# A change to a kernel

A Trainium2 kernel in Tile. Each change is traced through the code before it is run; then its result is given, and at the end why.

## The inputs

From the reference program:

~~~python
D_MODEL = 1024
BATCH = 1
SEQ = 256
DEPTH = 2
CHUNK = 64
EPS = 1e-6
POOL_WINDOWS = (2, 4, 8, 16)
POOL_GROUP = D_MODEL // 4
POOL_WIDTH = 4 * POOL_GROUP
SGU_LEN = 128
SGU_HEAD_DIM = 128
SGU_WIDTH = D_MODEL
SGU_HEADS = SGU_WIDTH // SGU_HEAD_DIM
GLA_HEADS = 4
GLA_KW = D_MODEL // 2
GLA_VW = D_MODEL
GLA_DK = GLA_KW // GLA_HEADS
GLA_DV = GLA_VW // GLA_HEADS
GLA_RANK = 16
GLA_TAU = 16.0
SB_HEAD_DIM = 128
SB_WIDTH = D_MODEL
SB_HEADS = SB_WIDTH // SB_HEAD_DIM
SB_QBLOCK = 128
EVEN_SIZES = (POOL_WIDTH, SGU_WIDTH, SGU_WIDTH, POOL_WIDTH + SGU_WIDTH)
ODD_SIZES = (GLA_KW, GLA_KW, GLA_VW, GLA_RANK, SB_WIDTH, SB_WIDTH, SB_WIDTH, GLA_VW + SB_WIDTH)
EVEN_IN = sum(EVEN_SIZES)
ODD_IN = sum(ODD_SIZES)
EVEN_MIX = POOL_WIDTH + SGU_WIDTH
ODD_MIX = GLA_VW + SB_WIDTH
N_EVEN = (DEPTH + 1) // 2
N_ODD = DEPTH // 2
DEPTH_2 = 1
MIX_WIDTH = D_MODEL
D_CONV = MIX_WIDTH // 2
D_SSM = MIX_WIDTH - D_CONV
CONV_HEAD_DIM = 64
CONV_HEADS = D_CONV // CONV_HEAD_DIM
def setup_inputs(seed=0):
    out = dict(first_inputs(seed))
    for name, value in second_inputs(seed + 1).items():
        if name != "x":
            out[name + "_2"] = value
    return out
def setup_inputs(seed=0):
    import zlib
    import numpy as np
    out = dict(_drawn_inputs(seed))
    spreads = {}
    factors = {'pool_scale': 4.191,
     'sgu_norm_g': 8.0,
     'sgu_b': 3.499,
     'gla_gate_b': 8.0,
     'gla_norm_g': 8.0,
     'ffn1_norm_2': 7.069,
     'lambda_re_2': 64.0,
     'lambda_im_2': 22.832,
     'log_dt_2': 26.8,
     'ssm_b_re_2': 32.608,
     'ssm_b_im_2': 33.008,
     'ssm_c_re_2': 34.808,
     'ssm_c_im_2': 32.248,
     'glu_b_2': 28.426,
     'out_norm_conv_2': 27.477,
     'out_norm_ssm_2': 24.925,
     'ffn2_norm_2': 8.0}
    for name, (base, spread) in spreads.items():
        noise = np.random.default_rng([zlib.crc32(name.encode()), seed]).standard_normal(out[name].shape)
        drawn = base * np.exp(spread * noise) if base else spread * noise
        out[name] = __import__('jax').numpy.asarray(drawn.astype(out[name].dtype))
    for name, factor in factors.items():
        out[name] = (out[name] * factor).astype(out[name].dtype)
    return out
~~~

## The kernel

This version passes the check below. Parts that the changes do not touch are left out, as marked.

~~~python
import math
from collections import deque
from contextlib import ExitStack
from itertools import chain
import numpy as np
import concourse.bass as bass
import concourse.tile as tile
from concourse import mybir
from concourse._compat import with_exitstack
F32 = mybir.dt.float32
F32R = mybir.dt.float32r
U32 = mybir.dt.uint32
# ... lines 13 to 16 left out
D = 1024
T = 256
# ... lines 19 to 24 left out
for _n, _w in (
    ("c", 8), ("cond", 8),
    ("ada0_sc", 8), ("ada0_sh", 8), ("g0", 8),
# ... lines 28 to 34 left out
    ("sg", 1), ("nsg", 1), ("one", 1), ("mhalf", 2),
# ... lines 36 to 50 left out
def host_arrays(i):
# ... lines 52 to 54 left out
    a["x"] = i["x"].reshape(2, 128, D)
    w = i["even_in_w"][0]
    a["we"] = _units_in(np.concatenate([w[:, 2048:3072], w[:, 0:2048], w[:, 3072:]], 1))
# ... lines 58 to 60 left out
    s = w[:, 2064:5136].reshape(D, 3, 2, 512)
# ... lines 62 to 66 left out
    for n in ("1", "2"):
        wg = i[f"ffn{n}_w_gate_2"][0].reshape(D, NFF, 1, 256)
        wu = i[f"ffn{n}_w_up_2"][0].reshape(D, NFF, 1, 256)
        a[f"wf{n}"] = _units_in(np.concatenate([wg, wu], 2).reshape(D, 2 * DFF))
# ... lines 71 to 75 left out
    ada = i["ada_w"].reshape(2, D, 3, D)
    wm = i["w_mod_2"][0].reshape(D, 9, D)
# ... lines 78 to 80 left out
    ab = i["ada_b"].reshape(2, 3, D)
    bm = i["b_mod_2"][0].reshape(9, D)
    two = lambda v: np.concatenate([v.T, v.T], 0)
    val = {
        "c": _col(i["c"][0]), "cond": _col(i["cond_2"][0]),
        "ada0_sc": _col(ab[0, 1]), "ada0_sh": _col(ab[0, 0]), "g0": _col(i["norm_g"][0]),
# ... lines 87 to 100 left out
        "one": np.ones((128, 1), f), "mhalf": np.full((128, 2), -0.5, f),
    }
    a["cols"] = np.ascontiguousarray(np.concatenate([val[n].astype(f, copy=False) for n in COLS], 1))
    a["rows"] = np.stack([
        i["sgu_b"][0].reshape(D), i["final_g"], i["final_norm_2"]])
# ... lines 106 to 113 left out
    cst = [np.eye(128), np.ones((128, 128)), r[:, None] > r[None, :], sw, r[:, None] < r[None, :],
           (r[:, None] <= r[None, :]) & (r[:, None] // 64 == r[None, :] // 64),
           np.tile(np.arange(T) % 64 != 0, (128, 1))]
    a["cst"] = np.ascontiguousarray(np.concatenate([np.asarray(m, f) for m in cst], 1))
    t = np.arange(T)
    pt = np.zeros((4, T, T), f)
    for g, wd in enumerate(WINDOWS):
# ... lines 121 to 128 left out
def build(ctx, tc, I, out, dbg=None):
# ... lines 130 to 145 left out
    V, A, P, PE = nc.vector, nc.scalar, nc.gpsimd, nc.tensor
    ctx.enter_context(tc.manual_schedule())
    big = lambda shape, name: bigp.tile(shape, F32, tag="big", name=name)
    t2 = lambda shape, name: tp.tile(shape, F32, tag="t2", name=name)
    aux = lambda shape, name: paux.tile(shape, F32, tag="aux", name=name)
    bank = lambda shape, name: pacc.tile(shape, F32, tag="acc", name=name)
# ... lines 152 to 154 left out
    nc.sync.dma_start(cols, I["cols"])
    col = lambda n, j=None, w=1: (
        cols[:, COLS[n][0]:COLS[n][0] + COLS[n][1]] if j is None else cols[:, COLS[n][0] + j:COLS[n][0] + j + w])
    x = [xp.tile([128, D], F32, name=f"x{t}") for t in range(2)]
    cst = cp.tile([128, 6 * 128 + T], F32, name="cst")
    ident, ones, tri, swap, strict, glam = (cst[:, 128 * j:128 * j + 128] for j in range(6))
    cstart = cst[:, 768:768 + T]
# ... lines 162 to 164 left out
    c1, c2 = sil[:, 0:8], sil[:, 8:16]
    def row(n):
        r = bcp.tile([128, D], F32, tag="bc", name=f"row_{n}", bufs=1)
        j = ROWS.index(n)
        nc.sync.dma_start(r, I["rows"][j:j + 1, :].to_broadcast([128, D]))
# ... lines 170 to 189 left out
    after = clock.after
# ... lines 191 to 195 left out
    def silu(dst, src):
        A.activation(dst, src, AF.Silu)
        table[0] = None
    def split(dst_hi, dst_lo, src):
        A.activation(dst_hi, src, AF.Copy)
        V.tensor_tensor(dst_lo, src, dst_hi.bitcast(F32), ALU.subtract)
    class Stream:
# ... lines 203 to 206 left out
        def add(self, kind, src, use=None):
            self.items.append((kind, src, use))
        def load(self):
            while self.loaded < len(self.items) and len(self.raws) + self.held < self.RAW:
                src = self.items[self.loaded][1]
                raw = rawp.tile([128, 2048], F32, tag="raw", name="raw")
                if callable(src):
                    src(raw)
                else:
                    nc.sync.dma_start(raw, src)
                self.raws.append(raw)
                self.loaded += 1
        def one(self, defer=None):
            self.load()
            kind, _, use = self.items[self.at]
            self.at += 1
            raw = self.raws.popleft()
            if kind == "w":
                hi = hp.tile([128, 2048], F32R, tag="hi", name="hi")
                lo = hp.tile([128, 2048], F32R, tag="lo", name="lo")
                A.activation(hi, raw, AF.Copy)
                rest = lambda: V.tensor_tensor(lo, raw, hi.bitcast(F32), ALU.subtract)
                if defer is None:
                    rest()
                else:
                    defer.append(rest)
                    self.held += 1
                self.ready.append((hi, lo))
                self.live += 1
            elif kind == "f":
                self.ready.append(raw)
                self.held += 1
            else:
                use(raw)
            self.load()
        def tick(self, n, mods=True, defer=None):
            while n and self.at < len(self.items):
# ... lines 244 to 246 left out
                kind = self.items[self.at][0]
                if kind == "w" and self.live >= self.LIVE or kind == "f" and self.held >= self.RAW or (
                        kind == "m" and not mods):
                    return
                n -= kind != "f"
                self.one(defer)
        def take(self, n):
            while len(self.ready) < n:
                self.one()
            return [self.ready.popleft() for _ in range(n)]
# ... lines 257 to 261 left out
    S = Stream()
    def block(release=0, units=1, mods=True):
        S.done(release)
        clock.run()
        if mods:
            next(side[0], None)
        S.tick(units, mods)
        clock.n += 1
    side = [iter(())]
    mods, ssm = {}, {}
# ... lines 272 to 274 left out
            pending.popleft()()
    def mod(kind, b, cv, bias, name, g=None, half=False):
        st = {}
        def use(u):
            def run(raw):
                if u == 0:
                    settle(1)
                    st["acc"] = accp.tile([128, D], F32, tag="acc", name="macc")
                acc = st["acc"]
                for jj in range(2):
                    j = 2 * u + jj
                    src = raw[:, jj * D:(jj + 1) * D]
                    if j == 0:
                        A.activation(acc, src, AF.Copy, scale=cv[:, 0:1])
                    else:
                        V.scalar_tensor_tensor(acc, src, cv[:, j:j + 1], acc, ALU.mult, ALU.add)
                if u == 3:
                    pending.append(final)
                    after(4, lambda: settle(0 if pending and pending[0] is final else 1))
            return run
        def final():
            acc = st["acc"]
            if kind == "gate":
                G = bcp.tile([128, D], F32, tag="gate", name=f"G_{name}")
                for h in range(2):
                    c = slice(h * 512, h * 512 + 512)
                    ps = aux([128, 512], "pgate")
                    PE.matmul(ps, lhsT=ones, rhs=acc[:, c], start=True, stop=False)
                    for k in range(4):
                        PE.matmul(ps[:, k * 128:k * 128 + 128], lhsT=col(bias, 4 * h + k).to_broadcast([128, 128]),
                                  rhs=ident, start=False, stop=k == 3)
                    A.activation(G[:, c], ps, AF.Copy, scale=0.5 if half else 1.0)
                mods["G_" + name] = G
                return
            ps = aux([128, 8], "pcol")
            for k in range(8):
                PE.matmul(ps[:, k:k + 1], lhsT=acc[:, k * 128:(k + 1) * 128], rhs=ones[:, 0:1], start=True, stop=True)
            v = cp.tile([128, 8], F32, name=f"{kind}_{name}")
            mods[f"{kind}_{name}"] = v
            V.tensor_tensor(v, ps, col(bias), ALU.add)
            if kind == "S":
                V.scalar_tensor_tensor(v, v, 1.0, col(g), ALU.add, ALU.mult)
        return [("m", I["mod"][b, u], use(u)) for u in range(4)]
    def weave(ws, ms=(), *spans):
        at, k = [[] for _ in ws], 0
        for lo, hi, n in spans:
            for j in range(n):
                at[lo + (hi - lo) * j // n].append(ms[k])
                k += 1
        assert k == len(ms)
        for w, others in zip(ws, at):
            for it in others:
                S.add(*it)
            S.add(*w)
    def load_ssm(raw, n, h):
        nc.sync.dma_start(raw, ssm[n][h])
    W = lambda arr, us: [("w", arr[u], None) for u in us]
    chunk_units = lambda arr, cs: W(arr, [2 * c + h for c in cs for h in range(2)])
    first = {}
    def first_mod(kind, b, n):
# ... lines 335 to 367 stand in the diff
        ins, outs = ([chunk_units(w, [c + j]) for j in order] for w, c in ((win, c0), (wout, 0)))
        return ins[0] + ins[1] + outs[0] + ins[2] + outs[1] + ins[3] + outs[2] + outs[3]
    def ffn_order(wi, wd):
        o = chunk_units(wi, [0, 1])
        for c in range(2, NFF):
            o += chunk_units(wi, [c]) + W(wd, [c - 2])
        return o + W(wd, [NFF - 2, NFF - 1])
    weave([("f", I["poolw"][0], None)] + chunk_units(I["we"], range(EARLY, 6)) + gate_order(I["we"], 6, I["weo"], EG),
          mod("S", 3, c1, "ada1_sc", "o", g="g1") + mod("H", 4, c1, "ada1_sh", "o")
          + mod("gate", 2, c1, "ada0_g", "e") + mod("S", 6, c2, "m_sc1", "f1", g="n_f1"), (0, 16, 12), (16, 23, 4))
    weave(chunk_units(I["wo"], range(10)) + gate_order(I["wo"], 10, I["woo"], OG),
          mod("H", 7, c2, "m_sh1", "f1")
          + mod("gate", 5, c1, "ada1_g", "o") + mod("gate", 8, c2, "m_g1", "f1", half=True)
          + mod("S", 9, c2, "m_sc2", "m", g="n_mix") + mod("H", 10, c2, "m_sh2", "m"), (6, 30, 20))
    weave(ffn_order(I["wf1"], I["wd1"]), mod("gate", 11, c2, "m_g2", "m")
          + mod("S", 12, c2, "m_sc3", "f2", g="n_f2") + mod("H", 13, c2, "m_sh3", "f2"), (6, 27, 12))
    weave(chunk_units(I["wm"], range(3)))
    for n, then in (("dW", chunk_units(I["wm"], [3])), ("dV", [])):
        for h in range(2):
            S.add("f", lambda raw, n=n, h=h: load_ssm(raw, n, h))
        weave(then)
    weave(W(I["glu"], [0]) + W(I["wmo"], range(4)))
    weave(ffn_order(I["wf2"], I["wd2"]), mod("gate", 14, c2, "m_g3", "f2", half=True), (6, 27, 4))
    wg = cp.tile([128, 8, 16], F32, name="wglr")
    wgh, wgl = (cp.tile([128, 8, 16], F32R, name=n) for n in ("wglrh", "wglrl"))
    def rstd_of(ss):
        w, parts = ss.shape[1], ss.shape[2]
        ms = sp.tile([128, w], F32, tag="ms", name="ms")
        if parts == 2:
            P.tensor_scalar(ms, ss[:, :, 0], ss[:, 0, 1:2], EPS, ALU.add, ALU.add)
        else:
            P.tensor_scalar(ms, ss[:, :, 0], EPS, None, ALU.add)
        r = sp.tile([128, w], F32, tag="rstd", name="rstd")
        P.tensor_tensor(r, ms, cols[:, COLS["mhalf"][0]:COLS["mhalf"][0] + w], ALU.pow)
        return r
    def sumsq(src, ss, n=D):
        junk = tp.tile([128, D], F32, tag="xn", name="junk", bufs=1)
        A.activation(junk[:, 0:src.shape[-1]], src, AF.Square, scale=1.0 / math.isqrt(n), accum_out=ss)
    def new_ss(w=1, parts=1):
        return sp.tile([128, w, parts], F32, tag=f"ss{w}{parts}", name="ss")
    def norm_a(t, ss):
        r = rstd_of(ss)
        xn = tp.tile([128, D], F32, tag="xn", name="xn", bufs=1)
        V.tensor_scalar(xn, x[t], r, None, ALU.mult)
        return xn
    def norm_b(xn, alloc=None):
        ps = [(alloc or aux)([128, 4, 128], "pT") for _ in range(2)]
        for k in range(8):
            PE.transpose(ps[k // 4][:, k % 4, :], xn[:, k * 128:(k + 1) * 128], ident)
        return ps
    def norm_c(t, ps, name):
        Sc, H = mods["S_" + name], mods["H_" + name]
        hs = [t2([128, 4, 128], "hT") for _ in range(2)]
        for k in range(4):
            A.activation(hs[0][:, k, :], ps[0][:, k, :], AF.Identity, scale=Sc[:, k:k + 1], bias=H[:, k:k + 1])
            V.tensor_scalar(hs[1][:, k, :], ps[1][:, k, :], Sc[:, 4 + k:5 + k], H[:, 4 + k:5 + k], ALU.mult, ALU.add)
        for hf in range(2):
            split(xh[:, hf * 4:hf * 4 + 4, tslice(t)], xl[:, hf * 4:hf * 4 + 4, tslice(t)], hs[hf])
    def mm3(ps, ah, al, bh, bl, start, stop):
        PE.matmul(ps, lhsT=ah, rhs=bh, start=start, stop=False)
        PE.matmul(ps, lhsT=ah, rhs=bl, start=False, stop=False)
        PE.matmul(ps, lhsT=al, rhs=bh, start=False, stop=stop)
    def tok(us, t, wait=False, mid=None, mods=True, steps=None):
        ps = mmt([128, 512], "ptok")
        ks = [(k, us[k // 4], slice((k % 4) * 512, (k % 4) * 512 + 512)) for k in range(8)]
        if wait:
            for k, (hi, _), c in ks:
                PE.matmul(ps, lhsT=xh[:, k, tslice(t)], rhs=hi[:, c], start=k == 0, stop=False)
                PE.matmul(ps, lhsT=xl[:, k, tslice(t)], rhs=hi[:, c], start=False, stop=False)
            for k, (_, lo), c in ks:
                PE.matmul(ps, lhsT=xh[:, k, tslice(t)], rhs=lo[:, c], start=False, stop=k == 7)
        else:
            for k, (hi, lo), c in ks:
# ... lines 441 to 444 left out
                if k == 4 and mid is None and steps is None:
                    S.done(t)
                    S.tick(1, mods)
                mm3(ps, xh[:, k, tslice(t)], xl[:, k, tslice(t)], hi[:, c], lo[:, c], k == 0, k == 7)
        return ps
    class Chan:
        def __init__(self, us, q, wait=False):
            self.ps = mmt([128, 2, T], "pchan")
            self.todo = deque()
            for j in range(2):
                three = [[], [], []]
                for k in range(8):
# ... lines 457 to 459 left out
                    for n, (a, b) in enumerate(((hi[:, c], xh), (hi[:, c], xl), (lo[:, c], xh))):
# ... lines 461 to 465 left out
                self.todo += [(j, a, b, n == 0, n == 23) for n, (j, a, b) in enumerate(order)]
        def run(self, n=16):
            for _ in range(min(3 * n, len(self.todo))):
# ... lines 469 to 476 left out
    def first_two(post, mid=None):
# ... lines 478 to 483 left out
        for j in range(2):
            post(j, 1, tok(us[j], 1, mods=j == 1 or mid is None))
# ... lines 486 to 496 left out
    class Out:
        def __init__(self):
            self.acc = [[bank([128, 512], f"acc{t}{h}") for h in range(2)] for t in range(2)]
            self.started = [False, False]
        def unit(self, t, u, yh, yl, last=False):
            hi, lo = u
            for k in range(2):
                for h in range(2):
                    c = slice(k * D + h * 512, k * D + h * 512 + 512)
                    mm3(self.acc[t][h], yh[:, k, :], yl[:, k, :], hi[:, c], lo[:, c], not self.started[t] and k == 0,
                        last and k == 1)
            self.started[t] = True
        def finish(self, t, gate):
            ss = new_ss(1, 2)
            for h in range(2):
                c = slice(h * 512, h * 512 + 512)
                tmp = t2([128, 512], "otmp")
                V.tensor_tensor(tmp, self.acc[t][h], gate[:, c], ALU.mult)
# ... lines 515 to 517 left out
    def y_split(y, yh, yl):
        ps = aux([128, 2, 128], "pyT")
# ... lines 520 to 522 left out
    class Next:
        def __init__(self, name, pre=None):
            self.name, self.pre, self.ps = name, pre, None
        def a(self, t, ss):
            if self.pre is not None:
                ss = self.pre(t, ss)
            self.xn = norm_a(t, ss)
        def b(self, t):
            norm_c(t, norm_b(self.xn), self.name)
    def tail(op, parts, gname, nxt):
        settle()
        G = mods["G_" + gname]
# ... lines 535 to 537 left out
        for t in range(2):
            for j, (u, y) in enumerate(parts):
# ... lines 540 to 553 left out
            nxt.a(t, ss)
            block(0, t, False)
    def gated(order, mix, gname, nxt, begin=None):
        ys, us = [], [None]
        def gate(n):
            q = n % 2
            if q == 0:
                us[0] = S.take(2)
            ps = chan(us[0], q)
            y = t2([128, 2, T], "y")
            silu(y, ps)
            V.tensor_tensor(y, y, mix(order[n // 2], q), ALU.mult)
            ys.append([yp.tile([128, 2, T], F32R, tag=g, name=g) for g in ("yh", "yl")])
            split(*ys[n], y)
            block(2 * q, 1 + q)
        part = lambda n, t: [v[:, :, tslice(t)] for v in ys[n]]
        for n in range(3):
            gate(n)
            if n == 1 and begin is not None:
                begin()
        op = Out()
        for n in range(3, 8):
            u = S.take(1)[0]
            for t in range(2):
                op.unit(t, u, *part(n - 3, t))
                block(t)
            gate(n)
        parts = [(S.take(1)[0], [part(n, t) for t in range(2)]) for n in range(5, 8)]
        tail(op, parts, gname, nxt)
    def show(n):
        if dbg is not None:
            for t in range(2):
                nc.sync.dma_start(dbg[n][t], x[t])
    def even(nxt):
        v, a = ([big([128, D], f"{n}{t}") for t in range(2)] for n in "va")
        def vnorm(t, r):
            V.tensor_scalar(v[t], v[t], r, None, ALU.mult)
        def post_v(j, t, ps):
            A.activation(v[t][:, j * 512:j * 512 + 512], ps, AF.Copy)
            if j == 1:
                ss = new_ss()
                sumsq(v[t], ss[:, 0])
                r = rstd_of(ss)
                after(1, lambda: vnorm(t, r))
        def post_a(j, t, ps):
            A.activation(a[t][:, j * 512:j * 512 + 512], ps, AF.Copy)
            if t == 1:
                after(1, lambda: pool1(j))
        pss = [[bank([128, 512], "ptok") if c < 2 else mmt([128, 512], "ptok") for _ in range(2)] for c in range(EARLY)]
        def half(c, n):
            hi, lo = S.take(1)[0]
            for t in range(2):
                for w in (hi, lo):
                    for k in range(4):
                        cs = slice(k * 512, k * 512 + 512)
                        for xx in ((xh, xl) if w is hi else (xh,)):
                            PE.matmul(pss[c][t], lhsT=xx[:, 4 * n + k, tslice(t)], rhs=w[:, cs],
                                      start=n == 0 and w is hi and k == 0 and xx is xh, stop=n == 1 and w is lo and k == 3)
                if n == 1:
                    post_v(c, t, pss[c][t]) if c < 2 else post_a(0, t, pss[c][t])
                    block(t)
            if n == 0:
                S.done(1)
# ... lines 617 to 623 stand in the diff
                        channel_multiplier=-1)
        sb = row("sgu_b").rearrange("p (h s) -> p h s", s=128)
        pt = big([128, 2, 4, 128], "pt")
        nc.sync.dma_start(pt, I["pt"].rearrange("p (t g s) -> p t g s", t=2, g=4))
        pc = cp.tile([128, 4, 16], F32, name="pcorner")
        nc.sync.dma_start(pc, I["pcorner"])
        for c in range(EARLY):
            half(c, 1)
        def sgu(j, q):
            ps = aux([128, 2, T], "psgu")
            z = t2([128, 2, T], "z")
            for h in range(2):
                hh = 4 * j + 2 * q + h
                for t in range(2):
                    PE.matmul(ps[:, h, tslice(t)], lhsT=v[t][:, hh * 128:hh * 128 + 128], rhs=sw[:, hh, :], start=True,
                              stop=True)
            for h in range(2):
                hh = 4 * j + 2 * q + h
                V.scalar_tensor_tensor(z[:, h, :].rearrange("p (t s) -> p t s", t=2),
                                       ps[:, h, :].rearrange("p (t s) -> p t s", t=2), col("sgu_g", hh),
                                       sb[:, hh:hh + 1, :].to_broadcast([128, 2, 128]), ALU.mult, ALU.add)
            s_ = slice(2 * q, 2 * q + 2)
            V.tensor_tensor(u[j][:, s_, :], u[j][:, s_, :], z, ALU.mult)
        st = {}
        def pool1(gp):
            pTt = big([128, 4, T], "pT")
            for gg in range(2):
                g = 2 * gp + gg
                ps = bank([128, 2, T], "ppool")
                for ct in range(2):
                    cs = slice(g * 256 + ct * 128, g * 256 + ct * 128 + 128)
                    PE.matmul(ps[:, ct, 0:128], lhsT=a[0][:, cs], rhs=pt[:, 0, g, :], start=True, stop=True)
                    PE.matmul(ps[:, ct, 128:256], lhsT=a[1][:, cs], rhs=pt[:, 1, g, :], start=True, stop=False)
                    PE.matmul(ps[:, ct, 128:144], lhsT=a[0][:, cs], rhs=pc[:, g, :], start=False, stop=True)
                A.activation(pTt[:, gg * 2:gg * 2 + 2, :], ps, AF.Copy)
            after(1, lambda: pool2(gp, pTt))
        ya = [None, None]
        def pool2(gp, pTt):
            pw = st["pw"].rearrange("p (g k d) -> p g k d", g=4, k=2)
            ya[gp] = big([128, 4, T], "ya")
            for gg in range(2):
                ps = bank([128, 2, T], "pya")
                for dt in range(2):
                    for ct in range(2):
                        PE.matmul(ps[:, dt, :], lhsT=pw[:, 2 * gp + gg, ct, dt * 128:dt * 128 + 128],
                                  rhs=pTt[:, gg * 2 + ct, :], start=ct == 0, stop=ct == 1)
                for dt in range(2):
                    k = 2 * gg + dt
                    A.activation(ya[gp][:, k, :], ps[:, dt, :], AF.Copy, scale=col("pool_s", 4 * gp + k))
            if gp == 1:
                S.free(1)
        st["pw"] = S.take(1)[0]
        by_token(lambda t, ps: post_a(1, t, ps))
        u = [big([128, 4, T], f"u{j}") for j in range(2)]
        for j in range(2):
            def post_u(q, ps):
                A.activation(u[j][:, 2 * q:2 * q + 2, :], ps, AF.Copy)
                after(1, lambda j=j: sgu(j, q))
            by_channel(post_u)
        gated(EG, lambda c, q: (ya + u)[c][:, 2 * q:2 * q + 2, :], "e", nxt)
    def odd(nxt_in, nxt):
        gw = bcp.tile([16, 768], F32, tag="bc", name="gatew", bufs=1)
        nc.sync.dma_start(gw[:, 0:512], I["gatew"])
        glr = gw[:, 512:768]
        v = [big([128, D], f"gv{t}") for t in range(2)]
        def post_v(j, t, ps):
            A.activation(v[t][:, j * 512:j * 512 + 512], ps, AF.Copy)
        first_two(post_v, nxt_in)
        ps = aux([16, T], "pglr")
        for k in range(8):
            mm3(ps, wgh[:, k, :], wgl[:, k, :], xh[:, k, :], xl[:, k, :], k == 0, k == 7)
        A.activation(glr, ps, AF.Copy)
        sq = [[None, None], [None, None]]
        def post_cm(w, hf):
            def post(q, ps):
                if q == 0:
                    sq[hf][w] = big([128, 4, T], "sqk")
                A.activation(sq[hf][w][:, 2 * q:2 * q + 2, :], ps, AF.Copy)
# ... lines 702 to 704 left out
        def decay():
            B, l = st["B"], st["l"] = big([128, 4, T], "bcum"), big([128, 4, T], "lsig")
            for hp_ in range(2):
                ps = aux([128, 2, T], "pdec")
# ... lines 709 to 711 left out
                for h in range(2):
                    hh = 2 * hp_ + h
                    V.tensor_scalar(B[:, hh, :], ps[:, h, :], col("gate_b", hh), None, ALU.add)
            A.activation(l, B, AF.Abs)
            after(1, decay2)
        def decay2():
            B, l = st["B"], st["l"]
            log_exp()
            A.activation(l, l, AF.Exp, scale=-1.0)
            A.activation(l, l, AF.Ln, bias=1.0)
# ... lines 722 to 725 left out
        def decay3():
            B, l = st["B"], st["l"]
            eP = st["q"] = big([128, 4, T], "eP")
            A.activation(eP, B, AF.Exp, scale=1.0 / 16)
# ... lines 730 to 733 left out
        def decay4():
            B, l = st["B"], st["l"]
            A.activation(l, l, AF.Exp, scale=1.0 / 16)
            A.activation(B, B, AF.Exp, scale=-1.0 / 16)
# ... lines 738 to 749 left out
        def post_k(p, ps):
# ... lines 751 to 753 left out
            if p == 1:
                att = st["att"] = big([128, 2, 4, 128], "att")
                P.memset(att, 0.0)
                after(1, gla_att)
        def gla_att():
            q, kb, l, att = st["q"], st["kb"], st["l"], st["att"]
            ke = st["ke"] = [yp.tile([128, 4, 128], F32, tag=n, name="ke") for n in ("yh", "yl")]
            for t in range(2):
                ps = aux([128, 4, 128], "pke")
                for h in range(4):
                    PE.transpose(ps[:, h, :], l[:, h, tslice(t)], ident)
                A.activation(ke[t], ps, AF.Copy)
            for t in range(2):
                ps = bank([128, 4, 128], "patt")
# ... lines 768 to 772 left out
        def gla_state(hp_):
            ke = st["ke"]
            Sx = st["S"] = [t2([128, 2, 256], "state") for _ in range(3)]
            for n in range(3):
                t, po = n // 2, (n % 2) * 64
                ps = aux([128, 2, 256], "pst")
# ... lines 779 to 782 left out
                if n == 0:
                    A.activation(Sx[0], ps, AF.Copy)
# ... lines 785 to 790 left out
        def gla_out(hp_):
            q, Sx, att = st["q"], st["S"], st["att"]
            for t in range(2):
                ps = bank([128, 2, 256], "pgo")
# ... lines 795 to 821 left out
        def gla_turn(hp_):
            ps = [aux([128, 2, T], "pyT") for _ in range(2)]
# ... lines 824 to 828 left out
            for k in range(4):
                A.activation(yc[hp_][k // 2][:, k % 2, :], ps[k // 2][:, k % 2, :], AF.Copy,
                             scale=col("gla_g", 4 * hp_ + k))
# ... lines 832 to 837 left out
        def sb_z(i):
            hf, h = i // 4, i % 4
            z = aux([128, 384], "pz")
# ... lines 841 to 845 left out
            A.activation(l, z, AF.Abs, scale=sc)
            A.activation(l, l, AF.Exp, scale=-1.0)
            A.activation(l, l, AF.Ln, bias=1.0)
# ... lines 849 to 854 left out
        def sb_after(i):
            lb, lm = hd[i]
            pa = aux([128, 384], "paft")
            PE.matmul(pa[:, 0:256], lhsT=tri, rhs=lm[:, 0:256], start=True, stop=False)
            PE.matmul(pa[:, 128:256], lhsT=ones, rhs=lm[:, 256:384], start=False, stop=True)
# ... lines 860 to 864 left out
        def sb_out(i):
            hf, h = i // 4, i % 4
            lb = hd.pop(i)[0]
            if h == 0:
                po[hf] = [bank([128, 2, T], f"psb{q}") for q in range(2)]
# ... lines 870 to 873 left out
            if h == 3:
                yd[hf] = sv[hf].rearrange("p t (k s) -> p (t k) s", s=T)
                for q in range(2):
                    A.activation(yd[hf][:, 2 * q:2 * q + 2, :], po[hf][q], AF.Copy)
# ... lines 878 to 885 left out
        def post_sv(hf):
            def post(t, ps):
                if t == 0:
                    sv[hf] = big([128, 2, 512], "sv")
                    if hf == 0:
                        after(0, sb)
                A.activation(sv[hf][:, t, :], ps, AF.Copy)
# ... lines 893 to 897 left out
        next(tables)
        by_token(post_sv(1), True)
        def begin():
            side[0] = tables
# ... lines 902 to 940 left out
    def reduce(E, dst, src, tmp):
        E.tensor_scalar(tmp, src, 1.0 / (2.0 * math.pi), MAGIC, ALU.mult, ALU.add)
        E.tensor_scalar(tmp, tmp, MAGIC, None, ALU.subtract)
        for j, c in enumerate((C1, C2, C3)):
            if E is P:
                q = ssm["tq"]
                E.tensor_scalar(q, tmp, -c, None, ALU.mult)
                E.tensor_tensor(dst, q, dst if j else src, ALU.add)
            else:
                E.scalar_tensor_tensor(dst, tmp, -c, dst if j else src, ALU.mult, ALU.add)
        E.tensor_scalar(dst, dst, 3.1415925, -3.1415925, ALU.min, ALU.max)
    def ssm_first():
        keep, work = (bcp.tile([128, D], F32, tag="gate", name=n) for n in ("par", "parw"))
# ... lines 954 to 960 left out
        dt, a, ea, em, th, ph, tm, s1, s2, oc, co, nr, den = (tile_s() for _ in range(13))
        ssm["tq"] = tile_s()
        log_exp()
        A.activation(dt, col("ldt"), AF.Exp)
        mul(a, col("lre"), dt)
        mul(th, col("lim"), dt)
        A.activation(ea, a, AF.Exp)
        A.activation(r8, a, AF.Exp, scale=8.0)
        yield
        reduce(P, ph, th, tm)
        mul(den, col("lre"), col("lre"))
        mul(tm, col("lim"), col("lim"))
# ... lines 973 to 975 left out
        A.activation(em, a, AF.Tanh, scale=0.5)
        A.activation(s1, ph, AF.Sin)
        A.activation(s2, ph, AF.Sin, scale=0.5)
# ... lines 979 to 1005 left out
        mul(fr, nr, col("lre"))
        mul(tm, ni, col("lim"))
        P.tensor_tensor(fr, fr, tm, ALU.add)
        mul(fi, ni, col("lre"))
        mul(tm, nr, col("lim"))
        P.tensor_tensor(fi, fi, tm, ALU.subtract)
        P.tensor_scalar(fi, fi, col("sg"), None, ALU.mult)
        mul(fr, fr, den)
        mul(fis, fi, den)
        P.tensor_scalar(pi, pi, col("sg"), None, ALU.mult)
# ... lines 1016 to 1024 left out
        for h in range(2):
# ... lines 1026 to 1031 left out
            A.activation(tmp, C_, AF.Sin, scale=0.5)
# ... lines 1033 to 1035 left out
            V.tensor_scalar(S_, S_, col("nsg"), None, ALU.mult)
            for j, v in enumerate((C_, S_)):
# ... lines 1038 to 1041 left out
    def outer(dst, d0, nd, m1, p1, m2, p2, gs):
# ... lines 1043 to 1046 left out
        tt = (big if nd > 1 else t2)(sh, "ssm_t")
# ... lines 1048 to 1050 left out
    def bc_pair(j):
        r = big([128, 2, 32, 16], "ssm_bc")
        nc.sync.dma_start(r, I["bc"][:, 2 * j:2 * j + 2].rearrange("p f (g c) -> p f g c", g=32))
        return r
    def ssm_in():
        par = big([128, 22 * G], "par")
# ... lines 1057 to 1063 left out
        bb = big([128, 2, 32, 16], "ssm_bb")
# ... lines 1065 to 1083 left out
        for gq in range(4):
            Wt = big([128, 8, 8, 16], "ssm_W")
# ... lines 1086 to 1088 left out
            for q in range(2):
                ps = aux([128, 4, 128], "pWT")
# ... lines 1091 to 1093 left out
                A.activation(WT, ps.rearrange("p g s -> p (g s)"), AF.Copy)
                c = (gq % 2) * D + q * 512
                A.dma_start(dW[gq // 2][:, c:c + 512], WT)
    def ssm_out():
# ... lines 1098 to 1101 left out
        V.tensor_scalar(ef, ef, col("nsg"), None, ALU.mult)
# ... lines 1103 to 1107 left out
        for gq in range(5):
            if gq < 4:
                vv, v0 = big([128, 8, 8, 16], "ssm_V"), t2([128, 8, 1, 16], "ssm_v0")
                gs = slice(gq * 8, gq * 8 + 8)
                yield from outer(vv, 1, 8, E1, pr3, E2, pi3, gs)
                for _ in outer(v0, 0, 1, E1, pr3, E2, pi3, gs):
                    pass
                c = (gq % 2) * D
                P.dma_start(dV[gq // 2][:, c:c + D], vv.rearrange("p g d c -> p (g d c)"))
            yield
            yield
            if gq < 4:
                for q in range(2):
                    ps = aux([16, 4, 128], "pK")
# ... lines 1122 to 1128 left out
                    A.activation(kk, ps, AF.Copy)
# ... lines 1130 to 1137 left out
        C_, S_, R = (big([128, G, 32], n) for n in ("rotC", "rotS", "R8"))
        for j, v in enumerate((C_, S_)):
# ... lines 1140 to 1145 left out
    def mixer(nxt_in, nxt):
        C_, S_, R = ssm["C"], ssm["S"], ssm["R"]
# ... lines 1148 to 1150 left out
        ur = big([128, 8, 4, 32], "ur")
        b = big([128, 2, 512], "b")
# ... lines 1153 to 1160 left out
        def u_copy(ps):
            ut = t2([128, 512], "ut")
            A.activation(ut, ps, AF.Copy)
            return ut
        def u_turn(t, ut):
            ps = aux([128, 4, 128], "puT")
# ... lines 1167 to 1169 left out
            src = ps.rearrange("p q (k s) -> p q k s", s=8)
            A.activation(dst[:, 0:2], src[:, 0:2], AF.Copy)
            V.tensor_copy(dst[:, 2:4], src[:, 2:4])
        st = {}
        def u_chunks():
            Z = st["Z"] = big([128, 8, 8, 16], "Z")
            for h in range(2):
                ps = aux([128, 4, 8, 16], "puZ")
# ... lines 1178 to 1181 left out
                if h == 0:
                    A.activation(dst, ps, AF.Copy)
                else:
                    V.tensor_copy(dst, ps)
        def u_steps():
            U2 = st["U2"] = big([128, 8, 4, 32], "U2")
            for h in range(2):
                ps = bank([128, 4, 4, 32], "puS")
# ... lines 1190 to 1193 left out
                if h == 0:
                    A.activation(dst, ps, AF.Copy)
# ... lines 1196 to 1202 left out
        tz = [yp.tile([128, 4, 128], F32, tag=g, name="taps") for _ in range(3) for g in ("yh", "yl")]
        for n in range(6):
            nc.sync.dma_start(tz[n], ssm["dT"][:, 4 * n:4 * n + 4, :])
        A.activation(b[:, 0, :], tok(ub, 0, mid=nxt_in), AF.Copy)
        rest = tp.tile([128, 8, 128], F32, tag="xn", name="taps", bufs=1)
# ... lines 1208 to 1215 left out
        ps = tok(ub, 1, steps={1: turn_1, 3: u_chunks, 6: u_steps})
        A.activation(b[:, 1, :], ps, AF.Copy)
# ... lines 1218 to 1225 left out
        V.tensor_scalar(hb, col("glu_b"), 0.5, None, ALU.mult)
        V.tensor_scalar(gain, col("on_ssm"), 0.25, None, ALU.mult)
        bT = big([128, 4, T], "bT")
        def b_turn(p):
            ps = aux([128, 2, T], "pbT")
# ... lines 1231 to 1234 left out
            A.activation(bT[:, 2 * p:2 * p + 2, :], ps, AF.Copy)
        def post_c(q, ps):
            A.activation(cc[:, 2 * q:2 * q + 2, :], ps, AF.Copy)
        def rotate(h):
            ps = aux([128, 16, 32], "pswap")
# ... lines 1240 to 1253 left out
        def to_states(h, w, n, between):
            ps = bank([128, 16, 32], "pB")
# ... lines 1256 to 1260 left out
        def from_states(h, between):
            pr = slice(64 * h, 64 * h + 64)
            pv = [bank([128, 4, 128], "pv") for _ in range(2)]
            for g8 in range(8):
# ... lines 1265 to 1270 left out
                if g8 % 4 == 3:
                    A.activation(Zy.rearrange("p s g c -> p g s c")[pr, g8 - 3:g8 + 1],
                                 pv[g8 // 4][pr].rearrange("p g (s c) -> p g s c", c=16), AF.Copy)
                if g8 in between:
                    between[g8]()
        def y_turn(h):
            pr = slice(64 * h, 64 * h + 64)
            ps = st["y", h] = aux([128, 8, 2, 32], "py")
# ... lines 1279 to 1282 left out
        c0, c1 = Chan(uc, 0), Chan(uc, 1)
# ... lines 1284 to 1286 left out
        Bt = big([128, 32, 32], "Bt")
        A.activation(Bt[:, hs(0), :], ps0, AF.Copy)
# ... lines 1289 to 1294 left out
        cc = big([128, 4, T], "cc")
        A.activation(Bt[:, hs(1), :], ps1, AF.Copy)
# ... lines 1297 to 1300 left out
        c1.run(3)
        turn(1)
        c1.run(6)
        back(0)
        post_c(1, c1.run())
        S.done(2)
        later()()
        Zy = big([128, 8, 8, 16], "Zy")
        def scaled(p, src, g, h_, l_):
            for j in range(2):
                A.activation(h_[p][:, j, :], src[:, 2 * p + j, :], AF.Copy, scale=g[:, 2 * p + j:2 * p + j + 1])
            def low():
                for j in range(2):
                    ct = 2 * p + j
                    V.scalar_tensor_tensor(l_[p][:, j, :], src[:, ct, :], g[:, ct:ct + 1], h_[p].bitcast(F32)[:, j, :],
                                           ALU.mult, ALU.subtract)
            return low
        def conv(p, ps):
# ... lines 1319 to 1321 left out
            w = lambda i, j: col("conv_w", i * 4 + 2 * p + j)
            for j in range(2):
                A.activation(yc[:, j, :], cc[:, 2 * p + j, :], AF.Copy, scale=w(2, j))
# ... lines 1325 to 1331 left out
            low = scaled(p, cc, col("on_conv"), mh, ml)
# ... lines 1333 to 1335 left out
        def squares(p, src, junk):
            junk.append(t2([128, 2, T], "junk3"))
            A.activation(junk[p], src[:, 2 * p:2 * p + 2, :], AF.Square)
        def half_norm(junk, n):
            ps = aux([128, 2], "pss")
            for t in range(2):
                for ct in range(4):
                    PE.matmul(ps[:, t:t + 1], lhsT=junk[ct // 2][:, ct % 2, tslice(t)], rhs=ones[:, 0:1],
# ... lines 1344 to 1346 left out
            P.tensor_tensor(r, ms, col("mhalf"), ALU.pow)
            return ms, r
        def unit(t, u, k, h_, l_, start=False, stop=False, mid=None):
            hi, lo = u
            for kk in range(2):
                for h in range(2):
                    c = slice(kk * D + h * 512, kk * D + h * 512 + 512)
                    mm3(acc[t][h], h_[k][:, kk, tslice(t)], l_[k][:, kk, tslice(t)], hi[:, c], lo[:, c],
# ... lines 1355 to 1357 left out
        def finish(t):
            ss = new_ss(1, 2)
            for h in range(2):
                c = slice(h * 512, h * 512 + 512)
                tmp = t2([128, 512], "otmp")
                V.scalar_tensor_tensor(tmp, acc[t][h], rc[:, t:t + 1], mods["G_m"][:, c], ALU.mult, ALU.mult)
# ... lines 1364 to 1366 left out
        un, g1 = big([128, 4, T], "un"), big([128, 4, T], "gelu")
        gh, gl = ([None, None] for _ in range(2))
        def gelu(p):
            s = slice(2 * p, 2 * p + 2)
            for j in range(2):
                ct = 2 * p + j
                V.scalar_tensor_tensor(un[:, ct, :].rearrange("p (k s) -> p s k", s=8), ur[:, :, ct, :], col("ssm_d", ct),
                                       st["y", p][:, :, j, :], ALU.mult, ALU.add)
            A.activation(g1[:, s, :], un[:, s, :], AF.Square, scale=math.sqrt(0.044715))
            yield
            V.scalar_tensor_tensor(g1[:, s, :], g1[:, s, :], 1.0, un[:, s, :], ALU.add, ALU.mult)
            A.activation(g1[:, s, :], g1[:, s, :], AF.Tanh, scale=math.sqrt(2.0 / math.pi))
            yield
            V.scalar_tensor_tensor(g1[:, s, :], g1[:, s, :], 1.0, un[:, s, :], ALU.add, ALU.mult)
            gh[p], gl[p] = (bigp.tile([128, 2, T], F32R, tag="big", name=n) for n in ("gh", "gl"))
            A.activation(gh[p], g1[:, s, :], AF.Copy)
# ... lines 1383 to 1385 left out
        def both(order, **gens):
            for n in order:
                next(gens[n])
# ... lines 1389 to 1399 left out
        mh, ml = ([yp.tile([128, 2, T], F32R, tag=g, name=g) for _ in range(2)] for g in ("yh", "yl"))
# ... lines 1401 to 1418 left out
        w0, w1 = S.take(2)
        acc = [[bank([128, 512], f"acc{h}") for h in range(2)] for _ in range(2)]
        mh2, ml2 = ([bigp.tile([128, 2, T], F32R, tag="big", name=n) for _ in range(2)] for n in ("mh", "ml"))
        for p in range(2):
            ps = mmt([128, 2, T], "pglu")
            for j in range(2):
                ct = 2 * p + j
                for k in range(4):
                    c = slice(k * 512 + ct * 128, k * 512 + ct * 128 + 128)
                    mm3(ps[:, j, :], ghi[:, c], glo[:, c], gh[k // 2][:, k % 2, :], gl[k // 2][:, k % 2, :], k == 0,
                        k == 3)
            for j in range(2):
                ct = 2 * p + j
                A.activation(un[:, ct, :], ps[:, j, :], AF.Tanh, scale=0.25, bias=hb[:, ct:ct + 1])
                V.scalar_tensor_tensor(g1[:, ct, :], un[:, ct, :], 1.0, g1[:, ct, :], ALU.add, ALU.mult)
            squares(p, g1, js)
        S.done(1)
        lo_3 = later()
        unit(0, w0, 0, mh, ml, start=True)
        mc, rc = half_norm(jc, 512)
        sc = sp.tile([128, 2], F32, tag="ratio", name="ratio", bufs=1)
        P.tensor_tensor(sc, mc, rc, ALU.mult)
        lo_2()
        unit(1, w0, 0, mh, ml, start=True)
        S.done(1)
        lo_a = later()
        rg = half_norm(js, 512 * 16)[1]
        P.tensor_tensor(sc, sc, rg, ALU.mult)
        lo_3()
        def scale_g():
            ps = aux([128, T], "pratio")
            for t in range(2):
                PE.matmul(ps[:, tslice(t)], lhsT=sc[:, t:t + 1].to_broadcast([128, 128]), rhs=ident, start=True, stop=True)
            for p in range(2):
                for ct in (2 * p, 2 * p + 1):
                    V.scalar_tensor_tensor(un[:, ct, :], g1[:, ct, :], gain[:, ct:ct + 1], ps, ALU.mult, ALU.mult)
                split(mh2[p], ml2[p], un[:, 2 * p:2 * p + 2, :])
        unit(0, w1, 1, mh, ml, mid=scale_g)
        settle()
        ws = S.take(2)
        unit(0, ws[0], 0, mh2, ml2)
        lo_a()
        unit(0, ws[1], 1, mh2, ml2, stop=True)
        ss = finish(0)
        nxt.a(0, ss)
        unit(1, w1, 1, mh, ml)
        S.done(1)
        lo_b = later()
        unit(1, ws[0], 0, mh2, ml2)
        S.done(1)
        nxt.b(0)
        lo_b()
        lo_c = later()
        unit(1, ws[1], 1, mh2, ml2, stop=True)
        S.done(1)
        ss = finish(1)
        lo_c()
        nxt.a(1, ss)
        S.tick(1, False)
        block(0, 0, False)
# ... lines 1479 to 1512 stand in the diff
    no, nf1, nm, nf2 = (Next(n) for n in ("o", "f1", "m", "f2"))
    def final_g(t, ss):
        r = rstd_of(ss)
        V.scalar_tensor_tensor(x[t], x[t], r, fg[0], ALU.mult, ALU.mult)
        ss = new_ss()
        sumsq(x[t], ss[:, 0])
        return ss
    class Last:
        def a(self, t, ss):
            r = rstd_of(ss)
            for h in range(2):
                c = slice(h * 512, h * 512 + 512)
                V.scalar_tensor_tensor(x[t][:, c], x[t][:, c], r, fg[0][:, c], ALU.mult, ALU.mult)
                nc.sync.dma_start(out[t][:, c], x[t][:, c])
# ... lines 1527 to 1533 stand in the diff
    after(30, lambda: fg.__setitem__(0, row("final_g")))
    odd(lambda: no.b(1), nf1)
    show("x2")
    side[0] = chain(side[0], ssm_out())
    ffn("f1", lambda: nf1.b(1), nm)
    for _ in side[0]:
        pass
    show("x3")
    mixer(lambda: nm.b(1), nf2)
    show("x4")
    after(4, lambda: fg.__setitem__(0, row("final_2")))
    ffn("f2", lambda: nf2.b(1), Last())
@with_exitstack
def kernel_body(ctx: ExitStack, tc: tile.TileContext, I: dict, out: bass.AP):
    build(ctx, tc, I, out)
def kernel(**inputs):
    import concourse.bacc as _bacc
    from concourse.bass_utils import run_bass_kernel_spmd as _run
    nc = _bacc.Bacc("TRN2", target_bir_lowering=False, num_devices=1)
    host = host_arrays(inputs)
    arrays = {f"in_{k}_dram": v for k, v in host.items()}
    I = {
        k: nc.dram_tensor(f"in_{k}_dram", v.shape, mybir.dt.from_np(v.dtype), kind="ExternalInput").ap()
        for k, v in host.items()
    }
    out = nc.dram_tensor("out_0_dram", (2, 128, D), F32, kind="ExternalOutput").ap()
    with tile.TileContext(nc) as tc:
        kernel_body(tc, I, out)
    r = _run(nc, [arrays], core_ids=[0])
    return r.results[0]["out_0_dram"].reshape(1, T, D)
~~~

## The check

Each version is built for the chip and then run in the instruction-level simulator with its race detector on. The run must end, and the outputs must be finite and agree with the reference within bounds. A version can fail by a data race, a semaphore race, a deadlock, NaN or inf, wrong values, a read of memory that it has not written, or a refusal by the build. The simulator fills memory that was never written with NaN and refuses most reads of bytes that still belong to an earlier tile. Tile gives a tile its slot at its first write; tiles of one tag take their slots in the order in which the code first writes them, while other ready work may be reordered; a deadlock over slots is found when the kernel is built. The race detector takes semaphore waits and drains, with what follows from them, as order. Queue order serves between TensorE's matmuls and transposes, except in the row-tile case below; on another engine it does not order a compute instruction's write after an earlier compute instruction's read, whatever the distance. It also counts as data races, when nothing orders them, two engines on one PSUM bank and 32-partition quadrant, reads included; two matmuls from different row tiles of one tiling mode into one bank and quadrant; and two Pool instructions in which different Q7 cores both read or both write the same 16 partitions, the cores being counted from each operand's start partition. A wait on an engine's compute instruction covers its earlier compute instructions. Most reads of SBUF or PSUM bytes last written under another tensor's name are refused, padding included.

## Change 1, to the kernel above

~~~diff
--- before.py
+++ after.py
@@ -335,33 +335,25 @@
         def use(kh):
             def run(raw):
                 if kind not in first:
-                    first[kind] = big([128, D], "macc")
+                    first[kind] = aux([128, 2, 2, 4], "pfirst")
                     mods[kind + "_e"] = cp.tile([128, 8], F32, name=kind + "_e")
-                acc = first[kind][:, n * 512:n * 512 + 512]
-                for jj in range(4):
-                    j = 4 * kh + jj
-                    src = raw[:, jj * 512:jj * 512 + 512]
-                    if j == 0:
-                        A.activation(acc, src, AF.Copy, scale=c1[:, 0:1])
-                    else:
-                        V.scalar_tensor_tensor(acc, src, c1[:, j:j + 1], acc, ALU.mult, ALU.add)
+                for k in range(4):
+                    for jj in range(4):
+                        c, j = jj * 512 + k * 128, 4 * kh + jj
+                        PE.matmul(first[kind][:, n, kh, k:k + 1], lhsT=raw[:, c:c + 128], rhs=c1[:, j:j + 1],
+                                  start=jj == 0, stop=jj == 3)
             return run
         return [("m", I["mod"][b, 2 * n + kh], use(kh)) for kh in range(2)]
-    def first_final(kind, n, bias):
-        ps = aux([128, 4], "pcol")
-        for k in range(4):
-            c = n * 512 + k * 128
-            PE.matmul(ps[:, k:k + 1], lhsT=first[kind][:, c:c + 128], rhs=ones[:, 0:1], start=True, stop=True)
+    def first_add(kind, n):
         v = mods[kind + "_e"][:, 4 * n:4 * n + 4]
-        V.tensor_tensor(v, ps, col(bias, 4 * n, 4), ALU.add)
+        V.tensor_tensor(v, first[kind][:, n, 0], col("ada0_s" + ("c" if kind == "S" else "h"), 4 * n, 4), ALU.add)
+        V.tensor_tensor(v, first[kind][:, n, 1], v, ALU.add)
         if kind == "S":
             V.scalar_tensor_tensor(v, v, 1.0, col("g0", 4 * n, 4), ALU.add, ALU.mult)
     EARLY = 3
-    for n in range(2):
-        for it in first_mod("S", 0, n) + first_mod("H", 1, n):
-            S.add(*it)
-        for it in W(I["we"], [2 * c + n for c in range(EARLY)]):
-            S.add(*it)
+    w0, w1 = (W(I["we"], [2 * c + n for c in range(EARLY)]) for n in range(2))
+    for it in first_mod("S", 0, 0) + first_mod("H", 1, 0) + w0 + first_mod("S", 0, 1) + first_mod("H", 1, 1) + w1:
+        S.add(*it)
     EG = (2, 3, 0, 1)
     OG = (2, 0, 1, 3)
     def gate_order(win, c0, wout, order):
@@ -617,7 +609,11 @@
         first_half(0)
         for c in range(EARLY):
             half(c, 0)
+            if c:
+                S.one()
+                S.one()
         first_half(1)
+        nc.sync.dma_start(cst[:, 256:], I["cst"][:, 256:])
         sw = big([128, 8, 128], "sguw")
         nc.sync.dma_start(sw, I["sguw"])
         P.affine_select(sw, sw, pattern=[[0, 8], [1, 128]], compare_op=ALU.is_ge, fill=0.0, base=0,
@@ -1479,34 +1475,31 @@
     ss0 = [new_ss(1, 1) for _ in range(2)]
     for t in range(2):
         nc.sync.dma_start(x[t], I["x"][t])
-    nc.sync.dma_start(cst, I["cst"])
+    nc.sync.dma_start(cst[:, 0:256], I["cst"][:, 0:256])
     S.load()
-    setup = ssm_first()
-    next(setup)
+    side[0] = ssm_first()
+    next(side[0])
     silu(sil, cols[:, 0:16])
     for t in range(2):
         sumsq(x[t], ss0[t][:, 0])
     rs0 = [rstd_of(ss0[t]) for t in range(2)]
     xT = [big([128, 4, T], "xT") for _ in range(2)]
     for t in range(2):
-        S.one()
         xn = tp.tile([128, D], F32, tag="xn", name="xn", bufs=1)
         V.tensor_scalar(xn, x[t], rs0[t], None, ALU.mult)
-        for n, ps in enumerate(norm_b(xn)):
+        for n, ps in enumerate(norm_b(xn, bank)):
             A.activation(xT[n][:, :, tslice(t)], ps, AF.Copy)
+    for _ in range(4):
+        S.one()
     def first_half(n):
-        for i in range(2 if n == 0 else 4):
-            S.one()
-            if i == 0 and n == 0 or i == 2:
-                first_final("S", n, "ada0_sc")
-        first_final("H", n, "ada0_sh")
-        Sc, H = mods["S_e"], mods["H_e"]
+        first_add("S", n)
+        first_add("H", n)
+        Sc, H = (mods[kind + "_e"][:, 4 * n:4 * n + 4] for kind in "SH")
         for k in range(4):
-            j = 4 * n + k
             if k % 2 == 0:
-                A.activation(xT[n][:, k, :], xT[n][:, k, :], AF.Identity, scale=Sc[:, j:j + 1], bias=H[:, j:j + 1])
+                A.activation(xT[n][:, k, :], xT[n][:, k, :], AF.Identity, scale=Sc[:, k:k + 1], bias=H[:, k:k + 1])
             else:
-                V.tensor_scalar(xT[n][:, k, :], xT[n][:, k, :], Sc[:, j:j + 1], H[:, j:j + 1], ALU.mult, ALU.add)
+                V.tensor_scalar(xT[n][:, k, :], xT[n][:, k, :], Sc[:, k:k + 1], H[:, k:k + 1], ALU.mult, ALU.add)
         for k in range(0, 4, 2):
             split(xh[:, 4 * n + k:4 * n + k + 2, :], xl[:, 4 * n + k:4 * n + k + 2, :], xT[n][:, k:k + 2, :])
     nc.sync.dma_start(wg, I["wglr"])
@@ -1527,7 +1520,6 @@
         def b(self, t):
             pass
     fg = [None]
-    side[0] = setup
     even(no)
     show("x1")
     nf1.pre = final_g
~~~

### Trace

1. Hunks in order.
 - Hunk 1: `first[kind]` goes from an SBUF "big" tile to a PSUM tile `aux([128, 2, 2, 4], "pfirst")`, tag "aux". Matmuls with `raw` stationary and a column of `c1` moving replace the A/V chain.
 - `first_final` becomes `first_add`: two V adds reading `first[kind][:, n, 0]` and `[:, n, 1]`. The queue is the same sequence, spelled out.
 - Hunk 2: two `S.one()` after `half(c, 0)` for c nonzero, and a DMA of `cst[:, 256:]`.
 - Hunk 3: `cst` is loaded only to column 256. `side[0]` holds `ssm_first()` early. `norm_b` takes `bank`. Four `S.one()` follow the transposes, and `first_half` loses its `S.one()` calls.
 - Hunk 4: `side[0] = setup` is removed.

2. Do the new matmuls form legal groups? Each has `lhsT=raw[:, c:c + 128]` (K=128, M=128) and `rhs=c1[:, j:j + 1]` (N=1), all F32 in SBUF, with output in PSUM. For kh=0, k=0: jj=0 reads raw columns 0..127 with c1 column 0, and jj=3 reads 1536..1663 with column 3. For kh=1, k=3, jj=3: raw columns 1920..2047 with c1 column 7. All lie within 2048 and 8 columns. The old code took the same `jj * 512` slices with the same scale, then summed over partitions with `ones`. Contracting partitions against the c1 column gives the sum over p and j of raw times c1, the same number.

3. Does one group's start spoil another? The Trainium skill's PSUM page says a first matmul clears the written bits of the whole bank on its quadrants, not the data. Here k is outer and jj inner, so column k gets start, three accumulations and stop before column k+1 starts. Clearing bits of a finished column leaves its data. kh=1 writes its own columns and V adds the halves. No open group is interrupted.

4. Are the V operands legal? `V.tensor_tensor(v, first[kind][:, n, 0], col(...), ALU.add)` has one PSUM input and one SBUF input, and so does the second add. The column names become "ada0_sc" and "ada0_sh", both in COLS. v is 4 wide, and the views `Sc`, `H` of width 4 are indexed by k, matching the former j = 4n+k.

5. Are the aux slots enough? `first["S"]` and `first["H"]` are both live until `first_half(1)`. The transposes now use `bank`. `half` writes `pss`, which comes from `bank` and `mmt`. No other aux allocation appears between the first matmul and `first_half(1)`: `block`, which advances `side[0]`, is called in `half` only when n == 1. The pool sizes are in lines left out, but passing code holds two aux tiles in `norm_b`, so two likely fit.

6. Is the split `cst` load covered? `ident` is columns 0..127 and `ones` 128..255, both in the first DMA. `tri`, `swap`, `strict`, `glam` and `cstart` start at 256 and are loaded before `half(c, 1)`. The first `next(side[0])` runs earlier; the printed part of that step uses `col` and tiles only, and some of its lines are left out. The removed `side[0] = setup` is replaced by the earlier assignment of the same generator.

7. Now the queue. Are all the "m" items run before they are read? Items by index:
 - 0, 1 = S n0 kh0, kh1
 - 2, 3 = H n0 kh0, kh1
 - 4, 5, 6 = w0 for c=0, 1, 2
 - 7, 8 = S n1 kh0, kh1
 - 9, 10 = H n1 kh0, kh1
 - 11, 12, 13 = w1

 The setup loop `for _ in range(4): S.one()` takes 0..3. `first_half(0)` reads S and H of n=0, both kh written. That is sound.

8. The c loop by hand. `take` runs `while len(self.ready) < n: self.one()`.
 - c=0: ready is empty, so item 4 is run and popped. `if c:` is false.
 - c=1: ready is empty, so item 5 is run and popped. Then two `S.one()`: the first runs item 6, a "w", which goes to ready; the second runs item 7 (S n1 kh0).
 - c=2: `S.take(1)` finds ready holding item 6 and pops it, calling no `one`. Then two `S.one()` run items 8 (S n1 kh1) and 9 (H n1 kh0).

 Total 4+1+1+2+0+2 = 10 items, indices 0..9. Item 10 (H n1 kh1) has not run.

9. Could something else run item 10? `half` with n=0 also calls `S.done(1)`, whose body is among the lines left out. Elsewhere `block` and `tok` call `S.done` and then a separate `S.tick`, so consuming is `tick`'s work, and `load` only issues DMAs without moving `self.at`. The old counts agree with a `done` that consumes nothing: 2 in setup, 2 in `first_half(0)`, 3 takes, 4 in `first_half(1)`, exactly items 0..10. The new `first_half` contains no `S.one()`. The first call after it is the take in `half(0, 1)`, which runs item 10 and then 11.

10. What does `first_half(1)` read? `first_add("S", 1)` reads columns written by items 7 and 8. `first_add("H", 1)` reads `first["H"][:, 1, 0]`, written by item 9, and then `first[kind][:, n, 1]` = `first["H"][:, 1, 1]`. The only writers of those four columns are the matmuls of item 10, traced later. Dependencies follow program order, so V's read precedes them. A start matmul changes bits, not data, so other columns' matmuls do not fill them. No printed aux user comes before, so the columns hold the NaN fill, or an earlier tile's bytes.

11. Does a refusal or race come earlier? Item 6 taken early holds one more hi/lo pair beside one being released. LIVE and the pool depth are in lines left out; nothing printed shows a cycle. The later matmuls of item 10 follow the V read as a tracked write after read, so no race results.

12. Weighing: matmul groups, operands, aux lifetime and the `cst` split hold. The certain fault on every schedule is the count in step 8: the H second-half columns for kh=1 are read by V before any instruction writes them. The forecast is a read of unwritten PSUM. Were it let through, NaN would spread through `xT[1]` to everything. The remaining doubt is the unseen body of `done`.

Verdict before the run: it reads memory that it has not written, or goes out of bounds (chance of passing: 13 in 100).

### Result

The version read memory that it had not written, or went out of bounds.

~~~text
RuntimeError: Attempt to read data for psum tensor pfirst_211 (id: 6) accessed memory that's uninitialized
~~~

## Why change 1 failed

Another version passed the same check. Against the failing version:

~~~diff
--- before.py
+++ after.py
@@ -606,12 +606,14 @@
                     block(t)
             if n == 0:
                 S.done(1)
+        S.one()
         first_half(0)
+        S.one()
+        S.one()
         for c in range(EARLY):
             half(c, 0)
-            if c:
-                S.one()
-                S.one()
+            S.one()
+        S.one()
         first_half(1)
         nc.sync.dma_start(cst[:, 256:], I["cst"][:, 256:])
         sw = big([128, 8, 128], "sguw")
~~~

Eleven queue items, indices 0 to 10, must run before `first_half(1)`. `first_mod` gives two items per call, so the order is 0–3 mods of n=0, 4–6 `w0`, 7–8 S of n=1, 9–10 H of n=1. The setup loop runs 0–3. `half(0, 0)` takes 4. `half(1, 0)` takes 5, and its two `S.one()` run 6 and 7. `half(2, 0)` finds 6 in `ready`, so its take runs nothing, and its two `S.one()` run 8 and 9. That is ten.

`first_add("H", 1)` then reads `first[kind][:, n, 1]`, whose only writer is item 10. The message names `pfirst_211` but not S or H; H is likely, as S is complete. The rule is in the code: `take` calls `one()` only while `ready` is short. The message confirms an uninitialized read.

The repair runs 4 before `first_half(0)`, then 5 and 6, then 7, 8, 9 in the loop and 10 after it. All eleven run before `first_half(1)`, a real cure. On a chip (not run) VectorE would add whatever those PSUM columns held: the PSUM page says nothing resets data within a process. H, and the outputs, would be wrong.

The trace in hindsight. Step 8 decided it: the take at c=2 finds item 6 already in `ready`, so only ten items run, recounted as 4+1+1+2+0+2. Step 10 followed that to the unwritten columns. Step 9 inferred from other callers that `S.done`, whose body is left out, consumes no item; the result agrees, since the repair brings the printed calls to eleven. Step 5 inferred from `norm_b` that two aux tiles likely fit, and step 11 left LIVE and the hi/lo depth open, because the lines that set them are left out; the passing version, which holds three weight pairs at once, settles that those slots suffice for it. The `cst` split and the transposes into `bank` also stand in the passing version.

To carry over. When explicit `S.one()` calls on a shared queue are moved among lazy `take` calls, list the items by index and count those run before each reader; an extra `one()` that runs a weight item makes the next `take(1)` run nothing.
